# A change to a kernel

A Trainium2 kernel in raw Bass. Each change is traced through the code before it is run; then its result is given, and at the end why.

## The inputs

From the reference program:

~~~python
D_MODEL = 1024
BATCH = 1
SEQ = 256
DEPTH = 1
DEC_BATCH = 1
DEC_SEQ = 256
PAST_LEN = 128
N_MOD = 6
D_SGU = D_MODEL
CHUNK = 128
SGU_HEADS = D_SGU // 128
SGU_HEAD_DIM = D_SGU // SGU_HEADS
D_POOL = D_MODEL
POOL_WINDOWS = (2, 4, 8, 16)
POOL_GROUPS = len(POOL_WINDOWS)
POOL_GROUP_DIM = D_POOL // POOL_GROUPS
N_BRANCH = 2
D_IN = 2 * D_SGU + D_POOL + N_BRANCH * D_MODEL
N_GROUPS = 4
EXPERTS_PER_GROUP = 8
N_EXPERTS = N_GROUPS * EXPERTS_PER_GROUP
TOP_K = 2
D_EXPERT = D_MODEL // 2
EXPERT_BLOCK = 128
ALPHA = (2.0 * DEPTH) ** 0.25
BETA = (8.0 * DEPTH) ** -0.25
LN_EPS = 1e-5
kernel_name = "hybrid_sgu_pool_hmoe_encoder"
_drawn_inputs = setup_inputs
def setup_inputs(seed: int = 0) -> dict:
    key = jax.random.key(seed)
    ks = jax.random.split(key, 32)
    def nrm(k, shape, scale):
        return jax.random.normal(k, shape, jnp.float32) * scale
    L, D = DEPTH, D_MODEL
    return {
        "x_prompt": nrm(ks[0], (BATCH, SEQ, D), 1.0),
        "x_sample": nrm(ks[1], (DEC_BATCH, DEC_SEQ, D), 1.0),
        "c_prompt": nrm(ks[2], (BATCH, D), 1.0),
        "c_sample": nrm(ks[3], (DEC_BATCH, D), 1.0),
        "w_mod": nrm(ks[4], (L, D, N_MOD * D), 0.5 * D ** -0.5),
        "b_mod": nrm(ks[5], (L, N_MOD * D), 0.01),
        "w_in": nrm(ks[6], (L, D, D_IN), D ** -0.5),
        "b_in": nrm(ks[7], (L, D_IN), 0.01),
        "w_spatial": nrm(ks[8], (L, SGU_HEADS, CHUNK, CHUNK), CHUNK ** -0.5),
        "b_spatial": 1.0 + nrm(ks[9], (L, SGU_HEADS, CHUNK), 0.1),
        "sgu_g": 1.0 + nrm(ks[10], (L, D_SGU), 0.05),
        "sgu_b": nrm(ks[11], (L, D_SGU), 0.01),
        "w_pool": nrm(ks[12], (L, POOL_GROUPS, POOL_GROUP_DIM, POOL_GROUP_DIM), POOL_GROUP_DIM ** -0.5),
        "pool_scale": 1.0 + nrm(ks[13], (L, D_POOL), 0.05),
        "w_branch_a": nrm(ks[14], (L, D_SGU, D), D_SGU ** -0.5),
        "w_branch_b": nrm(ks[15], (L, D_POOL, D), D_POOL ** -0.5),
        "w_out": nrm(ks[16], (L, D, D), BETA * D ** -0.5),
        "ln1_g": 1.0 + nrm(ks[17], (L, D), 0.05),
        "ln1_b": nrm(ks[18], (L, D), 0.01),
        "w_router_group": nrm(ks[19], (L, D, N_GROUPS), D ** -0.5),
        "b_router_group": nrm(ks[20], (L, N_GROUPS), 0.01),
        "w_router_expert": nrm(ks[21], (L, D, N_EXPERTS), D ** -0.5),
        "b_router_expert": nrm(ks[22], (L, N_EXPERTS), 0.01),
        "w_exp_gate": nrm(ks[23], (L, N_EXPERTS, D, D_EXPERT), D ** -0.5),
        "w_exp_up": nrm(ks[24], (L, N_EXPERTS, D, D_EXPERT), D ** -0.5),
        "w_exp_down": nrm(ks[25], (L, N_EXPERTS, D_EXPERT, D), BETA * D_EXPERT ** -0.5),
        "ln2_g": 1.0 + nrm(ks[26], (L, D), 0.05),
        "ln2_b": nrm(ks[27], (L, D), 0.01),
    }
def setup_inputs(seed=0):
    import zlib
    import numpy as np
    out = dict(_drawn_inputs(seed))
    spreads = {}
    factors = {'b_mod': 8.0,
     'b_in': 8.0,
     'b_spatial': 8.0,
     'sgu_g': 22.994,
     'sgu_b': 64.0,
     'pool_scale': 8.0,
     'ln1_b': 5.219,
     'b_router_group': 57.491,
     'b_router_expert': 51.264,
     'ln2_b': 6.241}
    for name, (base, spread) in spreads.items():
        noise = np.random.default_rng([zlib.crc32(name.encode()), seed]).standard_normal(out[name].shape)
        drawn = base * np.exp(spread * noise) if base else spread * noise
        out[name] = __import__('jax').numpy.asarray(drawn.astype(out[name].dtype))
    for name, factor in factors.items():
        out[name] = (out[name] * factor).astype(out[name].dtype)
    return out
~~~

## The kernel

This version passes the check below. Parts that the changes do not touch are left out, as marked.

~~~python
import concourse.bass as bass
from concourse import mybir
from contextlib import ExitStack, contextmanager
D = 1024
REQ = 2
SEQ = 256
TOK = REQ * SEQ
KC = D // 128
TILES = TOK // 128
HALF = 64
D_IN = 5 * D
NEXP = 32
NGRP = 4
EPG = NEXP // NGRP
DE = D // 2
FC = DE // 128
CAP = 64
ASSIGN = 2 * TOK
FURTHER = ASSIGN // CAP
LAST_ROW = (NEXP + FURTHER) * CAP
ROUNDS = NEXP + FURTHER + 8
WINDOWS = (2, 4, 8, 16)
ALPHA = 2.0 ** 0.25
EPS = 1e-5
BIG = -3.0e38
C_ID, C_LT, C_ONE, C_SEL, C_EDGE, C_IOTA, C_END = 0, 128, 256, 384, 512, 576, 608
SEG_V, SEG_P, SEG_GB, SEG_WB, SEG_U, SEG_GA, SEG_WA, SEG_WO = range(8)
NBLK = 64
def hybrid_encoder(nc, x_prompt, x_sample, c_prompt, c_sample, w_mod, b_mod, w_in, b_in, w_spatial,
# ... lines 30 to 33 left out
    ALU, ACT, AX = mybir.AluOpType, mybir.ActivationFunctionType, mybir.AxisListType
    packed_x = nc.dram_tensor("packed_x", (ASSIGN + 8 * CAP, D), f32).ap()
    round_y = nc.dram_tensor("round_y", (ROUNDS * CAP, D), f32).ap()
    ctx = ExitStack()
    with ctx:
        base = (nc.sbuf_base + 63) // 64 * 64
        def at(name, shape, dt, off):
            return nc.alloc_sbuf_tensor_at(name, shape, dt, offset=base + off)
        def sem(name):
            return ctx.enter_context(nc.semaphore(name))
        K = 1024
        SLOT = 48 * K
# ... lines 46 to 71 left out
        cst = at("cst", [128, C_END], f32, S0)
# ... lines 73 to 87 left out
        T0 = S0 + 9728
# ... lines 89 to 91 left out
        PADW = SEQ + 16
# ... lines 93 to 101 left out
        h2 = at("h2", [128, TILES, D], f32, T0 + 8192)
        h2_t = [at(f"h2_t{i}", [128, KC, 128], f32, T0 + 24576 + 4096 * i) for i in range(2)]
        wr = at("wr", [128, KC, NGRP + NEXP], f32, T0 + 33280)
        Q0 = T0 + 34432
        br_bc = at("br_bc", [128, NGRP + NEXP], f32, Q0)
        lg = at("lg", [128, TILES, NGRP + NEXP], f32, Q0 + 160)
        onehot = at("onehot", [128, 2, TILES, NEXP], f32, Q0 + 736)
        st8 = at("st8", [128, TILES, KC, 6], f32, Q0 + 736)
        both = at("both", [128, TILES + 1, NEXP], bf16, Q0 + 1760)
        place = at("place", [128, TILES, NEXP], f32, T0)
        seltmp = at("seltmp", [128, TILES, NGRP, EPG], f32, Q0 + 2272)
        q = [at(f"q{i}", [128, TILES, EPG], f32, Q0 + 2784 + 128 * i) for i in range(7)]
        q1 = at("q1", [128, 16, TILES], f32, Q0 + 3680)
        prod = at("prod", [128, TILES, NEXP], f32, T0 + 1024)
        rounds = at("rounds", [128, 5, NEXP], f32, T0 + 1536)
        before_m = at("before_m", [128, 2, 128], bf16, T0 + 512)
        assert Q0 + 3936 + base <= nc.sbuf_usable_end
        xrows = [at(f"xrows{i}", [CAP, D], f32, T0 + 4096 * i) for i in range(3)]
        x_t = [at(f"x_t{i}", [128, KC, CAP], f32, T0 + 12288 + 2048 * i) for i in range(3)]
        sg = at("sg", [CAP, DE], f32, T0 + 18432)
        hid = at("hid", [CAP, DE], f32, T0 + 20480)
        hid_t = at("hid_t", [128, FC, CAP], f32, T0 + 22528)
        yout = [at(f"yout{i}", [128, 512], f32, o) for i, o in enumerate((T0 + 23552, S0 + 3584, S0 + 5632))]
        xrows_x = at("xrows_x", [CAP, D], f32, T0 + 25600)
        x_t_x = at("x_t_x", [128, KC, CAP], f32, T0 + 29696)
        sg_x = at("sg_x", [CAP, DE], f32, T0 + 31744)
        hid_x = at("hid_x", [CAP, DE], f32, T0 + 33792)
        hid_t_x = at("hid_t_x", [128, FC, CAP], f32, T0 + 35840)
        yout_x = at("yout_x", [128, 512], f32, T0 + 36864)
        B = [ctx.enter_context(nc.psum_tensor(f"bank{i}", [128, 512], f32)) for i in range(8)]
        Z = B[0:2]
        TR = B[2:4]
        MX = B[4:6]
        MOD = B[6]
        COL = B[7]
        ident = cst[:, C_ID:C_ID + 128]
        ones = cst[:, C_ONE:C_ONE + 128]
# ... lines 139 to 153 left out
        s_scat = sem("s_scat")
# ... lines 155 to 192 left out
        dve_tr = sem("dve_tr")
        dve_d = sem("dve_d")
        dve_dlo = sem("dve_dlo")
        dve_wplo = sem("dve_wplo")
        dve_plo = sem("dve_plo")
        dve_vln = sem("dve_vln")
        dve_a = sem("dve_a")
        dve_alo = sem("dve_alo")
        dve_m = sem("dve_m")
        dve_mlo = sem("dve_mlo")
        dve_h2 = sem("dve_h2")
        dve_rt = sem("dve_rt")
        pool_pad = sem("pool_pad")
        pool_c = sem("pool_c")
        pool_win = sem("pool_win")
        e_gu = [sem(f"e_gu{s}") for s in range(3)]
        e_dn = [sem(f"e_dn{s}") for s in range(3)]
        e_x = [sem(f"e_x{s}") for s in range(3)]
        y_st = [sem(f"y_st{s}") for s in range(3)]
        x_st = sem("x_st")
        x_first = sem("x_first")
        x_x = sem("x_x")
        m_sem = {n: sem("e_" + n) for n in ("xtr", "xt", "gum", "silu", "hid", "htr", "ht", "ym", "yo")}
        x_sem = {n: sem("x_" + n) for n in ("xtr", "xt", "gum", "silu", "hid", "htr", "ht", "ym", "yo")}
        f_g = [sem(f"f_g{i}") for i in range(TILES)]
# ... lines 218 to 228 left out
        class Chain:
            def __init__(self, e, s):
                self.e, self.s, self.base, self.n = e, s, 0, 0
            def did(self, ins):
                ins.then_inc(self.s, 1)
                self.n += 1
            def sync(self):
                self.e.wait_ge(self.s, self.base + self.n)
            @contextmanager
            def loop(self, trips, per):
                start = self.base + self.n
                with self.e.Fori(0, trips) as t:
                    self.base, self.n = start + t * per, 0
                    yield t
                    assert self.n == per, (self.n, per)
                self.base, self.n = start + trips * per, 0
        def win_cols(seg, unit):
            first = {SEG_U: 0, SEG_V: D, SEG_P: 2 * D, SEG_GA: 3 * D, SEG_GB: 4 * D}[seg] + 512 * unit
            return w_in[0, :, first:first + 512]
        def unit_source(u):
            seg, half = u // 2, u % 2
            if seg in (SEG_WB, SEG_WA, SEG_WO):
                w = {SEG_WB: w_branch_b, SEG_WA: w_branch_a, SEG_WO: w_out}[seg]
                src = w[0, :, 512 * half:512 * half + 512]
            else:
                src = win_cols(seg, half)
            return src.rearrange("(k p) n -> p k n", p=128)
        def mod_source(m):
            r, kc = m // KC, m % KC
            return w_mod[0, kc * 128:kc * 128 + 128, r * 2048:r * 2048 + 2048].rearrange("p (j n) -> p j n", j=4)
        def gate_src(w, e):
            return w[0, bass.ds(e, 1), :, :].rearrange("a (p k) n -> p (a k) n", p=128)
        @block.sync
        def _(sp):
            def load_unit(u):
                if u >= 2:
                    sp.wait_ge(dve_wlo, 4 * (u - 1))
                sp.dma_start(raw[:, u % 2, :, :], unit_source(u)).then_inc(s_w[u % 2], 16)
            def load_mod(m):
                if m - 10 >= 0:
                    sp.wait_ge(pe_mod, m - 1)
                sp.dma_start(modraw[:, m % 2, :, :], mod_source(m)).then_inc(s_m[m % 2], 16)
            sp.dma_start(cst[:, :], consts).then_inc(s_param, 16)
            sp.dma_start(prow[0:40, :], b_in[0, :].rearrange("(a n) -> a n", n=128)).then_inc(s_param, 16)
            sp.dma_start(prow[40:48, :], pool_scale[0, :].rearrange("(a n) -> a n", n=128)).then_inc(s_param, 16)
# ... lines 274 to 292 left out
            def load_gate_up(e, s):
                sp.dma_start(gate_w[s][:, :, :], gate_src(w_exp_gate, e)).then_inc(e_gu[s], 16)
                sp.dma_start(up_w[s][:, :, :], gate_src(w_exp_up, e)).then_inc(e_gu[s], 16)
            def load_down(e, s):
                sp.dma_start(down_w[s][:, :, :], gate_src(w_exp_down, e)).then_inc(e_dn[s], 16)
            def load_expert(e, s):
                load_gate_up(e, s)
                load_down(e, s)
# ... lines 301 to 307 left out
            def load_rows(e, s, off):
                half = CAP // 2
                if isinstance(e, int) and e < 3:
                    sp.dma_start(xrows[s][:, :], packed_x[bass.ds(off, CAP), :]).then_inc(e_x[s], 16)
                    return
                is_few = sp.value_load(few[0:1, bass.ds(e, 1)], min_val=0, max_val=1)
                with sp.If(is_few > 0):
                    sp.dma_start(xrows[s][0:half, :], packed_x[bass.ds(off, half), :]).then_inc(e_x[s], 16)
                with sp.If(is_few < 1):
                    sp.dma_start(xrows[s][:, :], packed_x[bass.ds(off, CAP), :]).then_inc(e_x[s], 16)
            def offset(e):
                return sp.value_load(tab[0:1, 0, bass.ds(e, 1)], min_val=0, max_val=ASSIGN)
            def next_expert(e, s):
                done = sp.value_load(tab[0:1, 2, bass.ds(e - 2, 1)], min_val=0, max_val=16)
                sp.wait_ge(m_sem["gum"], e - 2)
                sp.sem_inc(sp_go, 1)
                sp.wait_ge(x_sem["gum"], done + 1)
                sp.sem_inc(sp_go, 1)
                load_rows(e, s, offset(e))
                load_gate_up(e, s)
                sp.wait_ge(m_sem["ym"], e - 2)
                sp.sem_inc(sp_go, 1)
                sp.wait_ge(x_sem["ym"], done + 1)
                sp.sem_inc(sp_go, 1)
                load_down(e, s)
                load_further_rows(e)
            def load_further_rows(e):
                more = sp.value_load(tab[0:1, 1, bass.ds(e, 1)], min_val=0, max_val=7)
                first = sp.value_load(tab[0:1, 2, bass.ds(e, 1)], min_val=0, max_val=FURTHER)
                with sp.If(more > 0):
                    sp.wait_ge(x_sem["xtr"], first + 1)
                    sp.sem_inc(sp_go, 1)
                    sp.dma_start(xrows_x[:, :], packed_x[bass.ds(sp.snap(offset(e) + CAP), CAP), :]).then_inc(x_first, 16)
            sp.wait_ge(s_scat, 16 * 8)
            sp.wait_ge(x_st, 16)
            sp.wait_ge(dve_rt, 3)
            for e in range(3):
                load_rows(e, e, offset(e))
            for e in range(3):
                load_further_rows(e)
            with sp.Fori(0, 9) as t:
                for k in range(3):
                    next_expert(3 + 3 * t + k, k)
            next_expert(30, 0)
            next_expert(31, 1)
        @block.gpsimd
        def _(pool):
            ch = Chain(pool, pool_c)
            pool.dma_start(ws_raw[:, :, :], w_spatial[0, :, :, :].rearrange("h p q -> p h q")).then_inc(s_ws, 16)
            for j in range(4):
                for r in range(REQ):
                    pool.dma_start(modrow[32 * j + r:32 * j + r + 1, :, :],
                                   b_mod[0:1, :].rearrange("a (g j n) -> a g j n", g=3, j=4)[:, :, j, :]).then_inc(s_bmod, 16)
# ... lines 361 to 374 left out
            for n in range(8):
# ... lines 376 to 399 left out
                part, c, width = edges[-1]
                pool.tensor_tensor(part, part, cst[:, c:c + width], ALU.mult).then_inc(pool_win, 1)
            pool.wait_ge(dve_d, 8)
            pool.dma_start(sgu_bc[:, 0, :], sgu_g[0, :].partition_broadcast(128)).then_inc(s_sgu, 16)
# ... lines 404 to 420 left out
            for j in range(2):
                for i in range(TILES):
                    pool.indirect_dma_start(packed_x[0:ASSIGN, :], bass.IndirectOffsetOnAxis(pos[:, j, i:i + 1], 0),
                                            h2[:, i, :], None, bounds_check=ASSIGN - 1, oob_is_err=False).then_inc(s_scat, 16)
            pool.wait_ge(dve_rt, 3)
            def store(y, turn, done, rows):
                row = turn * CAP
                pool.dma_start(round_y[bass.ds(row, rows), 0:512], y[0:rows, :]).then_inc(done, 16)
                pool.dma_start(round_y[bass.ds(row, rows), 512:1024], y[64:64 + rows, :]).then_inc(done, 16)
            def expert(e, s):
                off = pool.value_load(tab[0:1, 0, bass.ds(e, 1)], min_val=0, max_val=ASSIGN)
                more = pool.value_load(tab[0:1, 1, bass.ds(e, 1)], min_val=0, max_val=7)
                first = pool.value_load(tab[0:1, 2, bass.ds(e, 1)], min_val=0, max_val=FURTHER)
                def load_further(r):
                    pool.wait_ge(x_sem["xtr"], first + r + 1)
                    pool.sem_inc(pool_go, 1)
                    pool.dma_start(xrows_x[:, :], packed_x[bass.ds(pool.snap(off + (r + 1) * CAP), CAP), :]).then_inc(x_x, 16)
                def store_further(r):
                    turn = pool.snap(e + 1 + first + r)
                    pool.wait_ge(x_sem["yo"], first + r + 2)
                    pool.sem_inc(pool_go, 1)
                    store(yout_x, turn, x_st, CAP)
                turn = pool.snap(first + e)
                pool.wait_ge(m_sem["yo"], e + 1)
                pool.sem_inc(pool_go, 1)
                is_few = pool.value_load(few[0:1, bass.ds(e, 1)], min_val=0, max_val=1)
                with pool.If(is_few > 0):
                    store(yout[s], turn, y_st[s], CAP // 2)
                with pool.If(is_few < 1):
                    store(yout[s], turn, y_st[s], CAP)
                with pool.If(more > 1):
                    with pool.Fori(0, more - 1) as r:
                        load_further(r + 1)
                        store_further(r)
                with pool.If(more > 0):
                    store_further(more - 1)
# ... lines 457 to 485 left out
        def _(pe):
            def mm(out, lhsT, rhs, start=True, stop=True):
                return pe.matmul(out, lhsT, rhs, start=start, stop=stop, skip_group_check=True)
# ... lines 489 to 494 left out
            def mod_unit(src, kc):
                for j in range(4):
                    x = mm(MOD[32 * j:32 * j + 2, :], silu_c[:, :, kc], src[:, j, :], start=(kc == 0), stop=(kc == KC - 1))
                x.then_inc(pe_mod, 1)
            def mod_cols(g, j):
                if j:
                    pe.wait_ge(pe_modcol, 4 * g + j)
                for k in range(4):
                    c = 4 * j + k
                    x = mm(COL[:, 2 * c:2 * c + 2], modrow[32 * j:32 * j + 2, g, 128 * k:128 * k + 128],
                           ident[32 * j:32 * j + 2, 32 * j:32 * j + 2])
                x.then_inc(pe_modcol, 1)
            def mod_units0(first, last):
                for m in range(first, last):
                    pe.wait_ge(s_m0[m % 4], 16 * (m // 4 + 1))
                    mod_unit(modraw0[:, m % 4, :, :], m)
# ... lines 511 to 537 left out
            def transposes(k, zs, trs):
                pe.wait_ge(act_z, zs)
                if trs is not None:
                    pe.wait_ge(dve_tr, trs)
                for c in range(TILES):
                    x = pe.transpose(TR[k][:, 128 * c:128 * c + 128], g32[k][:, 128 * c:128 * c + 128], ident)
                x.then_inc(pe_tr, 1)
# ... lines 545 to 631 left out
            def broadcast(vec, banks):
                for c in range(2):
                    ch_id = 2 * vec + c
                    g, j = ch_id // 4, ch_id % 4
                    x = mm(banks[c][:, :], cst[32 * j:32 * j + 2, C_SEL:C_SEL + 128], modrow[32 * j:32 * j + 2, g, :])
                x.then_inc(pe_bc, 1)
# ... lines 638 to 642 left out
            def h2_transposes(i):
                pe.wait_ge(dve_h2, i + 1)
                for hb in range(2):
                    if i:
                        pe.wait_ge(act_rt, 2 * i - 1 + hb)
                    for k in range(4):
                        kc = 4 * hb + k
                        x = pe.transpose(TR[hb][:, 128 * k:128 * k + 128], h2[:, i, 128 * kc:128 * kc + 128], ident)
                    x.then_inc(pe_rt, 1)
# ... lines 652 to 661 left out
            def count(first, last, lhsT, src, start=False, stop=False):
                w = last - first + 1
                return mm(B[1][:, NEXP * first:NEXP * (last + 1)], lhsT,
                          both[:, src:src + w, :].rearrange("p i n -> p (i n)"), start=start, stop=stop)
# ... lines 666 to 669 left out
            x.then_inc(pe_lg, 1)
            def x_transposes(rows, bank, s):
                pe.sem_inc(pe_go, 1)
                view = rows[:, :].rearrange("c (p k) -> c k p", k=KC)
                for kc in range(KC):
                    x = pe.transpose(bank[:, CAP * kc:CAP * kc + CAP], view[:, kc, :], ident[0:CAP, 0:CAP])
                x.then_inc(s["xtr"], 1)
            def gate_up(xt, s, bank, sm):
                for kc in range(KC):
                    mm(bank[0:CAP, :], xt[:, kc, :], gate_w[s][:, kc, :], start=(kc == 0), stop=(kc == KC - 1))
                    x = mm(bank[CAP:128, :], xt[:, kc, :], up_w[s][:, kc, :], start=(kc == 0), stop=(kc == KC - 1))
                x.then_inc(sm["gum"], 1)
            def h_transposes(hd, bank, sm):
                pe.sem_inc(pe_go, 1)
                view = hd[:, :].rearrange("c (p f) -> c f p", f=FC)
                for fc in range(FC):
                    x = pe.transpose(bank[:, CAP * fc:CAP * fc + CAP], view[:, fc, :], ident[0:CAP, 0:CAP])
                x.then_inc(sm["htr"], 1)
            def down(ht, s, bank, sm):
                for fc in range(FC):
                    mm(bank[0:CAP, :], ht[:, fc, :], down_w[s][:, fc, 0:512], start=(fc == 0), stop=(fc == FC - 1))
                    x = mm(bank[CAP:128, :], ht[:, fc, :], down_w[s][:, fc, 512:1024], start=(fc == 0), stop=(fc == FC - 1))
                x.then_inc(sm["ym"], 1)
            def expert(e, s, turn, last=False):
                pe.wait_ge(e_gu[s], 32 * (turn + 1))
                pe.wait_ge(m_sem["xt"], e + 1)
                gate_up(x_t[s], s, B[0], m_sem)
                if not last:
                    n = (s + 1) % 3
                    pe.wait_ge(e_x[n], 16 * (turn + 1 + (1 if n == 0 else 0)))
                    x_transposes(xrows[n], B[2], m_sem)
                pe.wait_ge(m_sem["hid"], e + 1)
                h_transposes(hid, B[3], m_sem)
                pe.wait_ge(m_sem["ht"], e + 1)
                pe.wait_ge(e_dn[s], 16 * (turn + 1))
                if not (isinstance(e, int) and e == 0):
                    pe.wait_ge(m_sem["yo"], e)
                down(hid_t, s, B[1], m_sem)
                more = pe.value_load(tab[0:1, 1, bass.ds(e, 1)], min_val=0, max_val=7)
                first = pe.value_load(tab[0:1, 2, bass.ds(e, 1)], min_val=0, max_val=16)
                def further_round(turns):
                    pe.wait_ge(x_sem["yo"], turns + 1)
                    x_transposes(xrows_x, B[6], x_sem)
                    pe.wait_ge(x_sem["xt"], turns + 1)
                    gate_up(x_t_x, s, B[4], x_sem)
                    pe.wait_ge(x_sem["hid"], turns + 1)
                    h_transposes(hid_x, B[7], x_sem)
                    pe.wait_ge(x_sem["ht"], turns + 1)
                    down(hid_t_x, s, B[5], x_sem)
                with pe.If(more > 0):
                    having = pe.value_load(tab[0:1, 3, bass.ds(e, 1)], min_val=0, max_val=FURTHER)
                    others = pe.value_load(tab[0:1, 4, bass.ds(e, 1)], min_val=0, max_val=FURTHER)
                    pe.wait_ge(x_first, 16 * (having + 1))
                    pe.sem_inc(pe_go, 1)
                    further_round(first)
                    with pe.If(more > 1):
                        with pe.Fori(1, more) as r:
                            pe.wait_ge(x_x, 16 * (others + r))
                            pe.sem_inc(pe_go, 1)
                            further_round(pe.snap(first + r))
            pe.sem_inc(x_sem["xtr"], 1)
            pe.sem_inc(x_sem["ym"], 1)
            pe.sem_inc(x_sem["gum"], 1)
            pe.wait_ge(dve_rt, 3)
            pe.wait_ge(s_scat, 16 * 8)
            for _ in range(6):
                mm(B[1][:, :], ident, cst[:, 0:512])
            pe.wait_ge(e_x[0], 16)
            x_transposes(xrows[0], B[2], m_sem)
            for k in range(3):
                expert(k, k, 0)
            with pe.Fori(1, 10) as t:
                for k in range(3):
                    expert(3 * t + k, k, t)
            expert(30, 0, 10)
            expert(31, 1, 10, last=True)
            broadcast(5, (B[0], B[2]))
        @block.scalar
        def _(act):
            def copy(out, in_, scale=1.0):
                return act.activation(out, in_, ACT.Copy, scale=scale)
            def split_hi(b):
                u = b // 4
                act.wait_ge(s_w[u % 2], 16 * (u // 2 + 1))
                if b >= 2:
                    act.wait_ge(pe_blk, b - 1)
                copy(w_hi[b % 2][:, :, :], raw[:, u % 2, :, 128 * (b % 4):128 * (b % 4) + 128]).then_inc(act_whi, 1)
            act.wait_ge(dve_pro, 1)
            act.activation(silu_c[:, :, :].rearrange("p r k -> p (r k)"), COL[:, 48:64], ACT.Silu).then_inc(act_pro, 1)
# ... lines 759 to 761 left out
            for i in range(TILES):
                act.wait_ge(pe_xt, i + 1)
                for hb in range(2):
                    src = B[2 * (i % 2) + hb][:, :].rearrange("p (k r n) -> p k r n", k=4, r=REQ)
                    copy(n_view[:, 4 * hb:4 * hb + 4, :, i, :], src).then_inc(act_nt, 1)
            split_hi(0)
            act.wait_ge(dve_aff, 1)
# ... lines 769 to 773 left out
            split_hi(1)
            def run(seg, n, evac=None):
                b = 8 * seg + n
                if evac:
                    act.wait_ge(pe_blk, b + 1)
                    evac(n, n % 2, b)
                if b + 2 < NBLK:
                    split_hi(b + 2)
            def ev_v(n, i, b):
                if b >= 2:
                    act.wait_ge(pe_tr, b - 1)
                act.activation(g32[i][:, :], Z[i][:, :], ACT.Gelu_apprx_tanh, bias=pcol[:, 8 + n:9 + n]).then_inc(act_z, 1)
            for n in range(8):
                run(SEG_V, n, ev_v)
            def d_high(n):
                act.wait_ge(dve_d, n + 1)
                if n >= 2:
                    act.wait_ge(pe_pool, 2 * (n // 2))
                copy(d_hi[:, n % 2, :], d32[n % 2][:, :]).then_inc(act_dhi, 1)
            def pool_w_high(g):
                act.wait_ge(s_wp, 16)
                if g:
                    act.wait_ge(pe_pool, 2 * g)
                copy(wp_hi[:, :, :], wp_raw[:, g, :, :]).then_inc(act_wphi, 1)
            def pool_evac(g):
                for o in range(2):
                    act.wait_ge(pe_pool, 2 * g + o + 1)
                    if g:
                        act.wait_ge(dve_plo, 2 * g + o - 1)
                    act.activation(g32[o][:, :], MX[o][:, :], ACT.Copy,
                                   scale=pcol[:, 40 + 2 * g + o:41 + 2 * g + o]).then_inc(act_pt, 1)
                    act.wait_ge(act_pt, 2 * g + o + 1)
                    copy(a_hi[:, 2 * g + o, :], g32[o][:, :]).then_inc(act_phi, 1)
            def ev_p(n, i, b):
                if n >= 2:
                    act.wait_ge(dve_d, n - 1)
                else:
                    act.wait_ge(pool_pad, 2)
                    act.wait_ge(x_st, 16)
                act.activation(zpad[i][:, :, 8:8 + SEQ], Z[i][:, :].rearrange("p (r s) -> p r s", r=REQ),
                               ACT.Identity, bias=pcol[:, 16 + n:17 + n]).then_inc(act_z, 1)
            def pool_steps(n):
                if n:
                    d_high(n - 1)
                if n == 1:
                    pool_w_high(0)
                if n >= 4 and n % 2 == 0:
                    if n == 4:
                        act.wait_ge(dve_tr, 8)
                    pool_evac(n // 2 - 2)
                    if n < 10:
                        pool_w_high(n // 2 - 1)
# ... lines 826 to 828 left out
            def sigmoid(dst, col):
                def ev(n, i, b):
                    act.activation(dst[:, n, :], Z[i][:, :], ACT.Sigmoid, bias=pcol[:, col + n:col + n + 1]).then_inc(act_z, 1)
                return ev
# ... lines 833 to 845 left out
            def a_high(n):
                act.wait_ge(dve_a, n + 1)
                copy(a_hi[:, n, :], d32[n % 2][:, :]).then_inc(act_ahi, 1)
            def ev_u(n, i, b):
                if n >= 2:
                    act.wait_ge(dve_a, n - 1)
                act.activation(g32[i][:, :], Z[i][:, :], ACT.Gelu_apprx_tanh, bias=pcol[:, n:n + 1]).then_inc(act_z, 1)
# ... lines 853 to 861 left out
            for n in range(8):
                run(SEG_WA, n)
                act.wait_ge(dve_m, n + 1)
                copy(h_hi[:, n, :], d32[n % 2][:, :]).then_inc(act_mhi, 1)
            def ev_o(n, i, b):
                act.wait_ge(pe_tr, 8 + n - 1)
                for r in range(REQ):
                    x = act.activation(g32[i][:, :].rearrange("p (i r n) -> p i r n", i=TILES, r=REQ)[:, :, r, :],
                                       Z[i][:, SEQ * r:SEQ * r + SEQ].rearrange("p (i n) -> p i n", i=TILES), ACT.Copy,
                                       scale=mod_t[:, 2, n, r:r + 1])
                x.then_inc(act_z, 1)
# ... lines 873 to 877 left out
            def root2(i):
                act.wait_ge(dve_st, 4 + i)
                act.activation(rs[:, 6, i:i + 1], rs[:, 5, i:i + 1], ACT.Sqrt).then_inc(act_sq, 1)
            root2(0)
            for i in range(TILES):
                if i + 1 < TILES:
                    root2(i + 1)
                for hb in range(2):
                    act.wait_ge(pe_rt, 2 * i + hb + 1)
                    if i >= 2:
                        act.wait_ge(pe_lg, i - 1)
                    copy(h2_t[i % 2][:, 4 * hb:4 * hb + 4, :], TR[hb][:, :].rearrange("p (k n) -> p k n", k=4)).then_inc(act_rt, 1)
            act.wait_ge(dve_st, 8)
            act.activation(q1[:, 2:6, :].rearrange("p k i -> p (k i)"), q1[:, 6:10, :].rearrange("p k i -> p (k i)"), ACT.Exp).then_inc(act_rt, 1)
            act.wait_ge(dve_st, 9)
            act.activation(q1[:, 12, :], q1[:, 11, :], ACT.Exp).then_inc(act_rt, 1)
            act.wait_ge(dve_h2, TILES)
            copy(res[:, :, :], res[:, :, :], scale=ALPHA).then_inc(act_res, 1)
            def round_(sm, banks, sgb, ht, y, n, ones, stored, count):
                act.wait_ge(sm["gum"], n + ones + 1)
                act.activation(sgb[:, :], banks[0][0:CAP, :], ACT.Silu).then_inc(sm["silu"], 1)
                act.wait_ge(sm["htr"], n + 1)
                copy(ht[:, :, :].rearrange("p f c -> p (f c)"), banks[2][:, 0:FC * CAP]).then_inc(sm["ht"], 1)
                act.wait_ge(sm["ym"], n + ones + 1)
                if count is not None:
                    act.wait_ge(stored, count)
                copy(y[:, :], banks[1][:, :]).then_inc(sm["yo"], 1)
            act.sem_inc(x_sem["yo"], 1)
            act.wait_ge(dve_rt, 3)
            def expert(e, s, turn):
                round_(m_sem, (B[0], B[1], B[3]), sg, hid_t, yout[s], e, 0, y_st[s],
                       None if isinstance(turn, int) and turn == 0 else 32 * turn)
                more = act.value_load(tab[0:1, 1, bass.ds(e, 1)], min_val=0, max_val=7)
                first = act.value_load(tab[0:1, 2, bass.ds(e, 1)], min_val=0, max_val=FURTHER)
                with act.If(more > 0):
                    with act.Fori(0, more) as r:
                        turns = act.snap(first + r)
                        round_(x_sem, (B[4], B[5], B[7]), sg_x, hid_t_x, yout_x, turns, 1, x_st, 32 * turns + 16)
            for k in range(3):
                expert(k, k, 0)
            with act.Fori(1, 10) as t:
                for k in range(3):
# ... lines 920 to 922 left out
            def root(k):
                act.wait_ge(dve_st, 10 + k)
                act.activation(rs[:, 1, 2 * k:2 * k + 2], rs[:, 0, 2 * k:2 * k + 2], ACT.Sqrt).then_inc(act_sq, 1)
            for i in range(TILES):
# ... lines 927 to 930 left out
                else:
                    copy(y_first[i][:, :], y_first[i][:, :], scale=route_w[:, 0, i:i + 1]).then_inc(f_w, 1)
            root(0)
            for i in range(2):
# ... lines 935 to 944 left out
        def _(dve):
            ch = Chain(dve, dve_c)
            def link(ins):
                ch.did(ins)
                ch.sync()
            sq = [0]
            def rstd(first, w):
                c = slice(first, first + w)
                ch.sync()
                dve.tensor_scalar(rs[:, 0, c], mv[:, c, 1], EPS, None, ALU.add).then_inc(dve_st, 1)
                sq[0] += 1
                dve.wait_ge(act_sq, sq[0])
                link(dve.reciprocal(rs[:, 2, c], rs[:, 1, c]))
                link(dve.tensor_tensor(rs[:, 3, c], rs[:, 2, c], rs[:, 2, c], ALU.mult))
                link(dve.tensor_tensor(rs[:, 3, c], rs[:, 3, c], rs[:, 0, c], ALU.mult))
                link(dve.tensor_scalar(rs[:, 3, c], rs[:, 3, c], -0.5, 1.5, ALU.mult, ALU.add))
                link(dve.tensor_tensor(rs[:, 2, c], rs[:, 2, c], rs[:, 3, c], ALU.mult))
            def stats(src, i):
                for hb in range(2):
                    ch.did(dve.bn_stats(st[:, i, hb, :], src[:, 512 * hb:512 * hb + 512]))
                ch.sync()
                ch.did(dve.bn_aggr(mv[:, i, :], st[:, i, :, :].rearrange("p a b -> p (a b)")))
# ... lines 967 to 980 left out
            def mod_rows(g, done):
                dve.wait_ge(pe_mod, 8 * (g + 1))
                for j in range(4):
                    rows = modrow[32 * j:32 * j + 2, g, :]
                    x = dve.tensor_tensor(rows, MOD[32 * j:32 * j + 2, :], rows, ALU.add)
                    if g == 0 or j == 3:
                        x.then_inc(done, 1)
            def mod_cols(g, tiles):
                n = 8 * tiles
                dve.wait_ge(pe_modcol, 4 * g + tiles)
                dve.tensor_copy(mod_t[:, 2 * g:2 * g + tiles // 2, :, :].rearrange("p v k r -> p (v k r)"), COL[:, 0:n]).then_inc(dve_col, 1)
            def split_lo(b):
                u = b // 4
                par = b % 2
                dve.wait_ge(act_whi, b + 1)
                dve.tensor_tensor(w_lo[par][:, :, :], raw[:, u % 2, :, 128 * (b % 4):128 * (b % 4) + 128],
                                  w_hi[par][:, :, :].bitcast(f32), ALU.subtract).then_inc(dve_wlo, 1)
# ... lines 998 to 1005 left out
            def h_low(kc):
                dve.tensor_tensor(h_lo[:, kc, :], n_t[:, kc, :], h_hi[:, kc, :].bitcast(f32), ALU.subtract).then_inc(dve_hlo, 1)
# ... lines 1008 to 1019 left out
            def v_rows(n):
                dve.wait_ge(pe_tr, n + 1)
                dve.tensor_copy(v_nat[:, :, 128 * n:128 * n + 128],
                                TR[n % 2][:, :].rearrange("p (c n) -> p c n", c=TILES)).then_inc(dve_tr, 1)
# ... lines 1024 to 1028 left out
            def centred(n):
                g = n // 2
                w = WINDOWS[g]
                dve.wait_ge(pool_win, n + 1)
                dve.wait_ge(act_z, 8 + n + 1)
                if n >= 2:
                    dve.wait_ge(dve_dlo, n - 1)
                dve.scalar_tensor_tensor(out=d32[n % 2][:, :].rearrange("p (r s) -> p r s", r=REQ),
                                         in0=wsum[(g + 1) % 2][:, :, 8 - w // 2:8 - w // 2 + SEQ], scalar=1.0 / w,
                                         in1=zpad[n % 2][:, :, 8:8 + SEQ], op0=ALU.mult, op1=ALU.subtract).then_inc(dve_d, 1)
            def d_low(n):
                dve.wait_ge(act_dhi, n + 1)
                dve.tensor_tensor(d_lo[:, n % 2, :], d32[n % 2][:, :], d_hi[:, n % 2, :].bitcast(f32), ALU.subtract).then_inc(dve_dlo, 1)
            def pool_w_low(g):
                dve.wait_ge(act_wphi, g + 1)
                dve.tensor_tensor(wp_lo[:, :, :], wp_raw[:, g, :, :], wp_hi[:, :, :].bitcast(f32), ALU.subtract).then_inc(dve_wplo, 1)
            def pool_low(g):
                for o in range(2):
                    dve.wait_ge(act_phi, 2 * g + o + 1)
                    dve.tensor_tensor(a_lo[:, 2 * g + o, :], g32[o][:, :], a_hi[:, 2 * g + o, :].bitcast(f32),
                                      ALU.subtract).then_inc(dve_plo, 1)
            def pool_steps(n):
                if n >= 2:
                    d_low(n - 2)
                if n >= 5 and n % 2 == 1:
                    pool_low((n - 5) // 2)
                if 1 <= n <= 8:
                    centred(n - 1)
# ... lines 1057 to 1065 left out
            def v_norm(i):
                row = v_nat[:, i, :]
                link(dve.scalar_tensor_tensor(out=row, in0=row, scalar=mv[:, i, 0:1], in1=sgu_bc[:, 0, :], op0=ALU.subtract, op1=ALU.mult))
                dve.scalar_tensor_tensor(out=row, in0=row, scalar=rs[:, 2, i:i + 1], in1=sgu_bc[:, 1, :],
                                         op0=ALU.mult, op1=ALU.add).then_inc(dve_vln, 1)
# ... lines 1071 to 1108 left out
            def a_low(n):
                dve.wait_ge(act_ahi, n + 1)
                dve.tensor_tensor(a_lo[:, n, :], d32[n % 2][:, :], a_hi[:, n, :].bitcast(f32), ALU.subtract).then_inc(dve_alo, 1)
# ... lines 1112 to 1141 left out
            def block_stats(n):
                dve.wait_ge(dve_tr, 8 + n + 1)
                for i in range(TILES):
                    ch.did(dve.bn_stats(st8[:, i, n, :], res[:, i, 128 * n:128 * n + 128]))
            dve.wait_ge(s_xres, 32)
            def residual(n):
                dve.wait_ge(pe_tr, 8 + n + 1)
                part = res[:, :, 128 * n:128 * n + 128]
                dve.scalar_tensor_tensor(out=part, in0=part, scalar=ALPHA, in1=TR[n % 2][:, :].rearrange("p (c n) -> p c n", c=TILES),
                                         op0=ALU.mult, op1=ALU.add).then_inc(dve_tr, 1)
# ... lines 1152 to 1167 left out
            def gain1(i):
                row = res[:, i, :]
                return after(0, lambda: dve.scalar_tensor_tensor(out=row, in0=row, scalar=mv[:, i, 0:1], in1=ln1_bc[:, 0, :],
                                                                 op0=ALU.subtract, op1=ALU.mult))
            def bias1(i, gained):
                row = res[:, i, :]
                return after(gained, lambda: dve.scalar_tensor_tensor(out=row, in0=row, scalar=rs[:, 2, i:i + 1], in1=ln1_bc[:, 1, :],
                                                                      op0=ALU.mult, op1=ALU.add))
            def after(mark, emit):
                if mark:
                    dve.wait_ge(dve_c, mark)
                ch.did(emit())
                return ch.n
            def variance2(i, mark):
                for hb in range(2):
                    last = after(mark, lambda: dve.bn_stats(st[:, i, hb, :], res[:, i, 512 * hb:512 * hb + 512]))
                last = after(last, lambda: dve.bn_aggr(mv2[:, i, :], st[:, i, :, :].rearrange("p a b -> p (a b)")))
                dve.wait_ge(dve_c, last)
                dve.tensor_scalar(rs[:, 5, i:i + 1], mv2[:, i, 1:2], EPS, None, ALU.add).then_inc(dve_st, 1)
            def col(k, i):
                return rs[:, k, i:i + 1]
# ... lines 1189 to 1202 left out
                if i == 0:
                    dve.wait_ge(pe_bc, 2)
                part = [slice(512 * c, 512 * c + 512) for c in range(2)]
                k = [after(0, lambda c=c: dve.scalar_tensor_tensor(out=h2[:, i, part[c]], in0=res[:, i, part[c]], scalar=mv2[:, i, 0:1],
                                                                   in1=B[4 + c][:, :], op0=ALU.subtract, op1=ALU.mult)) for c in range(2)]
                dve.wait_ge(dve_c, n)
                for c in range(2):
                    dve.wait_ge(dve_c, k[c])
                    x = dve.scalar_tensor_tensor(out=h2[:, i, part[c]], in0=h2[:, i, part[c]], scalar=col(7, i), in1=B[6 + c][:, :],
                                                 op0=ALU.mult, op1=ALU.add)
                x.then_inc(dve_h2, 1)
            ch.sync()
            dve.wait_ge(pe_lg, TILES)
            NL = NGRP + NEXP
            link(dve.tensor_tensor(lg[:, :, :], B[0][:, 0:256].rearrange("p (i n) -> p i n", i=TILES)[:, :, 0:NL],
                                   br_bc[:, :].rearrange("p (a n) -> p a n", a=1).broadcast_to([128, TILES, NL]), ALU.add))
            def iota(w):
                return cst[:, C_IOTA:C_IOTA + w].rearrange("p (a n) -> p a n", a=1).broadcast_to([128, TILES, w])
            def col(k, w):
                return q1[:, k, :].rearrange("p (i a) -> p i a", a=1).broadcast_to([128, TILES, w])
            def first_max(src, w, kmax, kidx, tmp, out):
                link(dve.tensor_reduce(q1[:, kmax, :], src, AX.X, ALU.max))
                link(dve.tensor_tensor(tmp, src, col(kmax, w), ALU.is_equal))
                link(dve.scalar_tensor_tensor(out=tmp, in0=tmp, scalar=-64.0, in1=iota(w), op0=ALU.mult, op1=ALU.add))
                link(dve.tensor_reduce(q1[:, kidx, :], tmp, AX.X, ALU.min))
                link(dve.tensor_tensor(out, tmp, col(kidx, w), ALU.is_equal))
# ... lines 1229 to 1232 left out
            first_max(lgg, NGRP, 0, 1, q[0][:, :, 0:NGRP], oh_g)
            dve.tensor_tensor(q1[:, 6:10, :].rearrange("p g i -> p i g"), lgg, col(0, NGRP), ALU.subtract).then_inc(dve_st, 1)
            link(dve.tensor_tensor(seltmp[:, :, :, :], lg[:, :, NGRP:].rearrange("p i (g e) -> p i g e", g=NGRP),
                                   oh_g.rearrange("p i (g a) -> p i g a", a=1).broadcast_to([128, TILES, NGRP, EPG]), ALU.mult))
# ... lines 1237 to 1239 left out
            first_max(q[5][:, :, :], EPG, 13, 1, q[3][:, :, :], q[6][:, :, :])
            dve.tensor_tensor(q1[:, 11, :], q1[:, 13, :], q1[:, 10, :], ALU.subtract).then_inc(dve_st, 1)
            for j, oh in enumerate((q[4], q[6])):
                for i in range(TILES):
# ... lines 1244 to 1260 left out
            link(dve.tensor_copy(cnt, totals))
            link(dve.tensor_tensor_scan(cum, ones[:, 0:NEXP], cnt, 0.0, ALU.mult, ALU.add))
            link(dve.tensor_tensor(start, cum, cnt, ALU.subtract))
            link(dve.tensor_tensor(place[:, :, :], B[1][:, 0:NEXP * TILES].rearrange("p (i n) -> p i n", i=TILES),
                                   start.rearrange("p (a n) -> p a n", a=1).broadcast_to([128, TILES, NEXP]), ALU.add))
            for j in range(2):
                link(dve.tensor_tensor(prod[:, :, :], onehot[:, j, :, :], place[:, :, :], ALU.mult))
                link(dve.tensor_reduce(q1[:, j, :], prod[:, :, :], AX.X, ALU.add))
                x = dve.tensor_copy(pos[:, j, :], q1[:, j, :])
                if j == 0:
                    link(x)
            x.then_inc(dve_rt, 1)
            further, upto, earlier = rounds[:, 0, :], rounds[:, 1, :], rounds[:, 2, :]
            link(dve.tensor_copy(tab[0:1, 0, 0:NEXP], start[0:1, :]))
            link(dve.tensor_scalar(further, cnt, float(CAP), None, ALU.is_gt))
            for k in range(2, TOK // CAP):
                link(dve.scalar_tensor_tensor(out=further, in0=cnt, scalar=float(CAP * k), in1=further, op0=ALU.is_gt, op1=ALU.add))
            link(dve.tensor_copy(tab[0:1, 1, 0:NEXP], further[0:1, :]))
            link(dve.tensor_tensor_scan(upto, ones[:, 0:NEXP], further, 0.0, ALU.mult, ALU.add))
            link(dve.tensor_tensor(earlier, upto, further, ALU.subtract))
            link(dve.tensor_copy(tab[0:1, 2, 0:NEXP], earlier[0:1, :]))
            link(dve.tensor_copy(tab[0:1, 2, NEXP:NEXP + 1], upto[0:1, NEXP - 1:NEXP]))
            link(dve.tensor_scalar(rounds[:, 3, :], further, 0.0, None, ALU.is_gt))
            link(dve.tensor_tensor_scan(rounds[:, 4, :], ones[:, 0:NEXP], rounds[:, 3, :], 0.0, ALU.mult, ALU.add))
            link(dve.tensor_tensor(rounds[:, 3, :], rounds[:, 4, :], rounds[:, 3, :], ALU.subtract))
# ... lines 1286 to 1288 left out
            link(dve.tensor_tensor(earlier, earlier, cst[:, C_IOTA:C_IOTA + NEXP], ALU.add))
            link(dve.tensor_scalar(earlier, earlier, float(CAP), None, ALU.mult))
            link(dve.tensor_tensor(place[:, :, :], B[1][:, 0:NEXP * TILES].rearrange("p (i n) -> p i n", i=TILES),
                                   earlier.rearrange("p (a n) -> p a n", a=1).broadcast_to([128, TILES, NEXP]), ALU.add))
            for j in range(2):
                link(dve.tensor_tensor(prod[:, :, :], onehot[:, j, :, :], place[:, :, :], ALU.mult))
                link(dve.tensor_reduce(q1[:, j, :], prod[:, :, :], AX.X, ALU.add))
                x = dve.tensor_copy(pos_y[:, j, :], q1[:, j, :])
                if j == 0:
                    link(x)
            x.then_inc(dve_rt, 1)
            dve.wait_ge(dve_rt, 3)
            dve.wait_ge(s_scat, 16 * 8)
            dve.wait_ge(m_sem["xtr"], 1)
            dve.tensor_copy(x_t[0][:, :, :].rearrange("p k c -> p (k c)"), B[2][:, :]).then_inc(m_sem["xt"], 1)
            def expert(e, s, last=False):
                dve.wait_ge(m_sem["silu"], e + 1)
                dve.tensor_tensor(hid[:, :], B[0][CAP:128, :], sg[:, :], ALU.mult).then_inc(m_sem["hid"], 1)
                if not last:
                    dve.wait_ge(m_sem["xtr"], e + 2)
                    dve.tensor_copy(x_t[(s + 1) % 3][:, :, :].rearrange("p k c -> p (k c)"), B[2][:, :]).then_inc(m_sem["xt"], 1)
                more = dve.value_load(tab[0:1, 1, bass.ds(e, 1)], min_val=0, max_val=7)
                first = dve.value_load(tab[0:1, 2, bass.ds(e, 1)], min_val=0, max_val=16)
                with dve.If(more > 0):
                    with dve.Fori(0, more) as r:
                        turns = dve.snap(first + r)
                        dve.wait_ge(x_sem["xtr"], turns + 2)
                        dve.tensor_copy(x_t_x[:, :, :].rearrange("p k c -> p (k c)"), B[6][:, :]).then_inc(x_sem["xt"], 1)
                        dve.wait_ge(x_sem["silu"], turns + 1)
                        dve.tensor_tensor(hid_x[:, :], B[4][CAP:128, :], sg_x[:, :], ALU.mult).then_inc(x_sem["hid"], 1)
# ... lines 1319 to 1358 left out
_INS = ["x_prompt", "x_sample", "c_prompt", "c_sample", "w_mod", "b_mod", "w_in", "b_in", "w_spatial",
# ... lines 1360 to 1379 left out
def kernel(**inputs):
# ... lines 1381 to 1386 left out
    for name in _INS:
        a = _np.ascontiguousarray(inputs[name])
        arrays[f"in_{name}"] = a
        args.append(nc.dram_tensor(f"in_{name}", a.shape, _mybir.dt.from_np(a.dtype), kind="ExternalInput").ap())
    arrays["in_consts"] = constants()
    args.append(nc.dram_tensor("in_consts", (128, C_END), _mybir.dt.float32, kind="ExternalInput").ap())
    for i in range(REQ):
        args.append(nc.dram_tensor(f"out_{i}", (1, SEQ, D), _mybir.dt.float32, kind="ExternalOutput").ap())
# ... lines 1395 to 1398 left out
~~~

## The check

Each version is built for the chip and then run in the instruction-level simulator with its race detector on. The run must end, and the outputs must be finite and agree with the reference within bounds. A version can fail by a data race, a semaphore race, a deadlock, NaN or inf, wrong values, a read of memory that it has not written, or a refusal by the build. The simulator fills memory that was never written with NaN and refuses most reads of bytes that still belong to an earlier tile.

## Change 1, to the kernel above

~~~diff
--- before.py
+++ after.py
@@ -114,16 +114,18 @@
         q1 = at("q1", [128, 16, TILES], f32, Q0 + 3680)
         prod = at("prod", [128, TILES, NEXP], f32, T0 + 1024)
         rounds = at("rounds", [128, 5, NEXP], f32, T0 + 1536)
+        slots = at("slots", [128, CAP], f32, T0 + 2176)
+        sel = [at(f"sel{j}", [128, TILES, CAP], f32, T0 + 2432 + 1024 * j) for j in range(2)]
         before_m = at("before_m", [128, 2, 128], bf16, T0 + 512)
         assert Q0 + 3936 + base <= nc.sbuf_usable_end
         xrows = [at(f"xrows{i}", [CAP, D], f32, T0 + 4096 * i) for i in range(3)]
-        x_t = [at(f"x_t{i}", [128, KC, CAP], f32, T0 + 12288 + 2048 * i) for i in range(3)]
+        x_t = [at(f"x_t{i}", [128, KC, CAP], f32, T0 + o) for i, o in enumerate((29696, 14336, 16384))]
         sg = at("sg", [CAP, DE], f32, T0 + 18432)
         hid = at("hid", [CAP, DE], f32, T0 + 20480)
         hid_t = at("hid_t", [128, FC, CAP], f32, T0 + 22528)
         yout = [at(f"yout{i}", [128, 512], f32, o) for i, o in enumerate((T0 + 23552, S0 + 3584, S0 + 5632))]
         xrows_x = at("xrows_x", [CAP, D], f32, T0 + 25600)
-        x_t_x = at("x_t_x", [128, KC, CAP], f32, T0 + 29696)
+        x_t_x = at("x_t_x", [128, KC, CAP], f32, T0 + 12288)
         sg_x = at("sg_x", [CAP, DE], f32, T0 + 31744)
         hid_x = at("hid_x", [CAP, DE], f32, T0 + 33792)
         hid_t_x = at("hid_t_x", [128, FC, CAP], f32, T0 + 35840)
@@ -202,6 +204,9 @@
         dve_mlo = sem("dve_mlo")
         dve_h2 = sem("dve_h2")
         dve_rt = sem("dve_rt")
+        dve_sel = sem("dve_sel")
+        pe_sel = sem("pe_sel")
+        act_sel = sem("act_sel")
         pool_pad = sem("pool_pad")
         pool_c = sem("pool_c")
         pool_win = sem("pool_win")
@@ -341,6 +346,7 @@
             sp.wait_ge(s_scat, 16 * 8)
             sp.wait_ge(x_st, 16)
             sp.wait_ge(dve_rt, 3)
+            sp.wait_ge(m_sem["xtr"], 1)
             for e in range(3):
                 load_rows(e, e, offset(e))
             for e in range(3):
@@ -727,15 +733,18 @@
                             pe.wait_ge(x_x, 16 * (others + r))
                             pe.sem_inc(pe_go, 1)
                             further_round(pe.snap(first + r))
+            pe.wait_ge(dve_sel, 1)
+            for i in range(TILES):
+                for c in range(2):
+                    x = mm(B[3][CAP * c:CAP * c + CAP, :], sel[0][:, i, :], h2[:, i, 512 * c:512 * c + 512],
+                           start=(i == 0), stop=(i == TILES - 1))
+            x.then_inc(pe_sel, 1)
+            pe.wait_ge(act_sel, 2)
+            x_transposes(xrows_x, B[2], m_sem)
             pe.sem_inc(x_sem["xtr"], 1)
             pe.sem_inc(x_sem["ym"], 1)
             pe.sem_inc(x_sem["gum"], 1)
             pe.wait_ge(dve_rt, 3)
-            pe.wait_ge(s_scat, 16 * 8)
-            for _ in range(6):
-                mm(B[1][:, :], ident, cst[:, 0:512])
-            pe.wait_ge(e_x[0], 16)
-            x_transposes(xrows[0], B[2], m_sem)
             for k in range(3):
                 expert(k, k, 0)
             with pe.Fori(1, 10) as t:
@@ -891,6 +900,9 @@
             act.activation(q1[:, 2:6, :].rearrange("p k i -> p (k i)"), q1[:, 6:10, :].rearrange("p k i -> p (k i)"), ACT.Exp).then_inc(act_rt, 1)
             act.wait_ge(dve_st, 9)
             act.activation(q1[:, 12, :], q1[:, 11, :], ACT.Exp).then_inc(act_rt, 1)
+            act.wait_ge(pe_sel, 1)
+            for c in range(2):
+                copy(xrows_x[:, 512 * c:512 * c + 512], B[3][CAP * c:CAP * c + CAP, :]).then_inc(act_sel, 1)
             act.wait_ge(dve_h2, TILES)
             copy(res[:, :, :], res[:, :, :], scale=ALPHA).then_inc(act_res, 1)
             def round_(sm, banks, sgb, ht, y, n, ones, stored, count):
@@ -904,6 +916,7 @@
                 copy(y[:, :], banks[1][:, :]).then_inc(sm["yo"], 1)
             act.sem_inc(x_sem["yo"], 1)
             act.wait_ge(dve_rt, 3)
+            act.wait_ge(s_scat, 16 * 8)
             def expert(e, s, turn):
                 round_(m_sem, (B[0], B[1], B[3]), sg, hid_t, yout[s], e, 0, y_st[s],
                        None if isinstance(turn, int) and turn == 0 else 32 * turn)
@@ -1212,6 +1225,8 @@
                                                  op0=ALU.mult, op1=ALU.add)
                 x.then_inc(dve_h2, 1)
             ch.sync()
+            ch.did(dve.tensor_copy(slots[:, 0:NEXP], cst[:, C_IOTA:C_IOTA + NEXP]))
+            ch.did(dve.tensor_scalar(slots[:, NEXP:CAP], cst[:, C_IOTA:C_IOTA + NEXP], float(NEXP), None, ALU.add))
             dve.wait_ge(pe_lg, TILES)
             NL = NGRP + NEXP
             link(dve.tensor_tensor(lg[:, :, :], B[0][:, 0:256].rearrange("p (i n) -> p i n", i=TILES)[:, :, 0:NL],
@@ -1270,6 +1285,11 @@
                 if j == 0:
                     link(x)
             x.then_inc(dve_rt, 1)
+            for j in range(2):
+                ch.did(dve.tensor_tensor(sel[j][:, :, :], slots[:, :].rearrange("p (a n) -> p a n", a=1).broadcast_to([128, TILES, CAP]),
+                                         q1[:, j, :].rearrange("p (i a) -> p i a", a=1).broadcast_to([128, TILES, CAP]), ALU.is_equal))
+            ch.sync()
+            dve.tensor_tensor(sel[0][:, :, :], sel[0][:, :, :], sel[1][:, :, :], ALU.add).then_inc(dve_sel, 1)
             further, upto, earlier = rounds[:, 0, :], rounds[:, 1, :], rounds[:, 2, :]
             link(dve.tensor_copy(tab[0:1, 0, 0:NEXP], start[0:1, :]))
             link(dve.tensor_scalar(further, cnt, float(CAP), None, ALU.is_gt))
@@ -1298,9 +1318,9 @@
                     link(x)
             x.then_inc(dve_rt, 1)
             dve.wait_ge(dve_rt, 3)
-            dve.wait_ge(s_scat, 16 * 8)
             dve.wait_ge(m_sem["xtr"], 1)
             dve.tensor_copy(x_t[0][:, :, :].rearrange("p k c -> p (k c)"), B[2][:, :]).then_inc(m_sem["xt"], 1)
+            dve.wait_ge(s_scat, 16 * 8)
             def expert(e, s, last=False):
                 dve.wait_ge(m_sem["silu"], e + 1)
                 dve.tensor_tensor(hid[:, :], B[0][CAP:128, :], sg[:, :], ALU.mult).then_inc(m_sem["hid"], 1)
~~~

### Trace

1. The diff, hunk by hunk.
 - Buffers: `slots` at T0+2176 (256 B); `sel[0]` at T0+2432 and `sel[1]` at T0+3456 (1024 B each). `x_t[0]` moves to T0+29696 and `x_t_x` to T0+12288.
 - Semaphores `dve_sel`, `pe_sel`, `act_sel` are added.
 - SP gains `sp.wait_ge(m_sem["xtr"], 1)` before the first row loads.
 - PE gains eight selection matmuls into B[3] and transposes `xrows_x` into B[2]. It loses the waits on `s_scat` and on `e_x[0]` at 16, and the six warm-up matmuls.
 - ACT gains two copies B[3] to `xrows_x`, and a wait on `s_scat`.
 - DVE gains the writes of `slots` and `sel`; its `s_scat` wait moves behind the copy into `x_t[0]`.

2. Bytes of the new names. `rounds` takes 5·32·4 = 640 B, T0+1536 to 2176, so `slots` ends at 2432, `sel[0]` at 3456 and `sel[1]` at 4480. `h2` starts at 8192. `place`, `before_m` and `prod` end at 1536. Among printed names that are live, nothing is shared. `xrows[0]` (0 to 4096) and `xrows[1]` (4096 to 8192) do share bytes with `sel`. Their loads follow SP's wait on `m_sem["xtr"]`, which PE reaches only after `act_sel`, hence after the matmuls that read `sel[0]`; the add that reads `sel[1]` precedes `dve_sel`. Earlier tenants of T0 sit in lines left out.

3. Values of the selection. The two writes fill `slots` with 0..31 and 32..63. Both are counted by `ch.did`, and the following `link` syncs. `q1[:, j, :]` holds the position per token for j = 0 and 1, each reduce being linked. `sel[j][p,i,n]` is therefore 1 where token (p,i) has position n. `ch.sync()` covers both before the add. Later the pos_y loop rewrites q1, after that sync. Expert 0 starts at position 0, so out[n] = Σ sel·h2 equals rows 0..63 of `packed_x`. The values agree with the old load.

4. Selection matmuls. lhsT is [128, 64], rhs [128, 512]; outputs are B[3][0:64] and B[3][64:128]. Could the two interleaved groups clear each other's bits? The PSUM page of the Trainium skill says that `first_mm` clears the bank only in the quadrants written. The halves are quadrants 0–1 and 2–3, so each group accumulates over i = 0..3 undisturbed. B[3] is TR[1]; its last printed user is ACT's `h2_t` copy, which precedes the logits, which precede `pe_lg`, which DVE awaits before `dve_sel`. All `h2` tiles were awaited by `dve_h2` in `h2_transposes`.

5. ACT copies. `act.wait_ge(pe_sel, 1)` precedes both; each reads 64 partitions and writes `xrows_x` at partitions 0..63. `xrows_x` spans 25600 to 29696, over `h2_t`, whose PE reads ended at `pe_lg` = 4. PE then waits `act_sel` at 2 and transposes, so all 64 rows and 1024 columns are written first. B[3] is written again in `h_transposes`, behind the same wait.

6. Is there a cycle? DVE reaches `dve_sel` after `pe_lg` and after ACT's Exp steps, both ahead of the new waits. PE then reaches `pe_sel`, ACT `act_sel`, PE `m_sem["xtr"]` = 1; SP's new wait is met. PE waits `dve_rt` 3 only afterwards, and DVE needs nothing from SP to get there. No cycle in the printed lines.

7. `x_t[0]` is written before `s_scat`. It spans 29696 to 31744, beyond `h2` (ending at 24576), so the scatters still reading `h2` are untouched. `x_t_x` (12288 to 14336) lies in `h2`, but its writer is in `expert`, after DVE's moved wait. `sg`, `hid_t` and `yout[0]` are written by ACT after its new `s_scat` wait; `hid` by DVE after its own. The sites that replace the removed PE wait hold.

8. Does a further load overwrite `xrows_x` under the first transposes? PE's `pe.sem_inc(x_sem["xtr"], 1)` is a sequencer increment and need not follow their completion. SP's wait on `m_sem["xtr"]`, attached to the last transpose, closes this for `x_first`. Pool's `load_further(r + 1)` starts with r = 0, so it waits for first + 2, after a real further round.

9. The removed wait `pe.wait_ge(e_x[0], 16)`. SP still runs `for e in range(3): load_rows(e, e, offset(e))`, so expert 0's 64 rows are still loaded into `xrows[0]` and raise `e_x[0]` to 16. PE waits on `e_x[n]` only inside `expert`. Expert 0 waits `e_x[1]` ≥ 16; expert 1 waits `e_x[2]` ≥ 16; expert 2 has n = 0 and waits `e_x[0]` ≥ 16·2 = 32. Who now observes the first 16 alone? No printed line.

10. Next writer of `xrows[0]`: `next_expert(3, 0)`. Before `load_rows(3, 0, ...)` it waits `m_sem["gum"]` ≥ 1 and `x_sem["gum"]` ≥ done + 1. The first is expert 0's `gate_up`, which needs `e_gu[0]` and `m_sem["xt"]` = 1. That chain now runs `xrows_x` → B[2] → `x_t[0]` and never touches `e_x[0]`. Formerly PE's wait at 16 stood ahead of it. `x_sem["gum"]` depends on further rounds, whose `x_first` and `x_x` are other DMAs' semaphores; it is already 1 from PE's increment if expert 0 has no further round.

11. Does the SP queue order the two loads? The DMA page of the Trainium skill says that two DMAs on the same engine or queue are not ordered in their writes, and that only the full completion semaphore is an order. The second load may also take 32 rows (`is_few`), which splits differently. Thus expert 0's load and expert 3's load both write `xrows[0]` with no wait between them. Nothing reads the first, yet late bytes of it could replace expert 3's.

12. Could the count at 32 mislead PE? Expert 2's wait needs all of both loads, since expert 6's load needs `m_sem["gum"]` ≥ 4, after expert 3. The threshold itself is met in only one way. Middle trip t = 5, k = 2: e = 17, wait 16·7 = 112, matching loads 0, 3, …, 18. Last: expert 29 at t = 9 waits 16·11 = 176, eleven loads up to expert 30. Counts agree, so no hang.

13. Weighing. Values, counts, space and the new chain close. What remains is the pair of unordered writes to `xrows[0]` by SP's DMAs for experts 0 and 3, caused by dropping the wait on `e_x[0]` at 16 while keeping the load. The time between them is long in practice, so wrong values are improbable. A detector that works from waits should report a data race; one that takes a single queue's DMAs as ordered would let it through. The forecast is a data race, with real doubt on that last point.

Verdict before the run: it fails with a data race (chance of passing: 38 in 100).

### Result

The version failed with a data race.

~~~text
RaceCondition: Single-core race (core 0)
WRITE(xrows0_144) without proper synchronization with prior op WRITE(xrows0_144) that updates e_x0 to 16, but this WRITE only waited on e_x0 >= 0. Both are SDMA packets (numbered per (queue, engine) ring, over the whole run, in the order their producers registered them): prior is packets on HWDGE queue of SP (qSPDynamicHW) engines 0,1,2,3,4,5,6,7,8,9,10,11,12,13,14,15 (#56 on engine 0); current is packets on HWDGE queue of SP (qSPDynamicHW) engines 0,1,2,3,4,5,6,7,8,9,10,11,12,13,14,15 (#59 on engine 0): same ring (engine 0), but no packet from #56 up to (not including) #59 carries DMB or WB,  [cut]
Prior Instruction I-276 :  SP DMACopy out=[dt.float32@xrows0_144_set:[[1024, 64], [1, 1024]], R64[SP_bcreg0_lo:SP_bcreg0_hi]] in=[dt.float32@packed_x_set:R[SP_tmp_274][[1024, 64], [1, 1024]], R64[SP_bcreg0_lo:SP_bcreg0_hi]] queue=qSPDynamicHW mode=Copy oob_is_err=True cce_op=AluOpType.bypass single_packet=False ant_dge_precooked=False  update:S[e_x0]+=16
Current Instruction I-493 :  SP DMACopy out=[dt.float32@xrows0_144_set:[[1024, 32], [1, 1024]], R64[SP_bcreg0_lo:SP_bcreg0_hi]] in=[dt.float32@packed_x_set:R[SP_tmp_491][[1024, 32], [1, 1024]], R64[SP_bcreg0_lo:SP_bcreg0_hi]] queue=qSPDynamicHW mode=Copy oob_is_err=True cce_op=AluOpType.bypass single_packet=False ant_dge_precooked=True  update:S[e_x0]+=16
~~~

## Trying a fix

Steps 9 to 11 found it: prior I-276 (64 rows, `e_x0` to 16) is expert 0's load; current I-493 (32 rows, waited `e_x0` >= 0) is expert 3's `is_few` load. SP must observe 16 first; rows 32 to 63 are still read as the first load left them. The message is cut.

~~~diff
--- before.py
+++ after.py
@@ -352,4 +352,5 @@
             for e in range(3):
                 load_further_rows(e)
+            sp.wait_ge(e_x[0], 16)
             with sp.Fori(0, 9) as t:
                 for k in range(3):
~~~

SP waits for all 16 increments of expert 0's load before it can issue expert 3's load into `xrows[0]`, so the two writes are ordered. The awaited load needs nothing later, so no cycle arises, and PE's counts from 32 stay right. `xrows[1]` and `xrows[2]` already have such waits in PE. The remaining risk is a second race that the first one hid, in the moved buffers or over left-out lines. Chance of passing: 87 in 100.

The patched version passed the check.

The run passed, so SP's wait cures the fault, and no second one showed in the simulator; the patched version was not run on a chip. "SP must observe 16 first" is too strong: a wait in PE ahead of expert 0's `gate_up` would serve too. The patch holds SP until the load lands, and keeps expert 0's load. That rows 32 to 63 need it was not tested.

## Why change 1 failed

By the DMA page of the Trainium skill, neither a shared queue nor a shared engine orders two DMAs' writes; the full completion semaphore does. Before the change, PE's wait on `e_x[0]` stood ahead of `gate_up`, whose `m_sem["gum"]` gates `next_expert(3, 0)`. By that page a chip may land late bytes of expert 0 over expert 3's rows; such a run is not shown.

The trace in hindsight. The forecast was right, and steps 9 to 11 decided it. Step 13 has no support for "The time between them is long in practice": SP issues its first row loads only after `s_scat`, `x_st` and `dve_rt` at 3, while PE's `gate_up` for expert 0 needs `dve_rt` at 3 and no longer `s_scat`, so `m_sem["gum"]` may already be 1. The result settles step 13's doubt: the detector does not take the writes of one queue's DMAs as ordered. With the one wait added, the patched version passed, which bears out the missing order that steps 9 to 11 found. In step 11, "Nothing reads the first" is false in this run: expert 3's load is the one of 32 rows, and the `x_transposes(xrows[n], B[2], m_sem)` of expert 2 reads all 64, so rows 32 to 63 are read as expert 0's load left them.

To carry over. When a change drops a wait on a DMA's semaphore but keeps the DMA, check what still waits for that DMA's full count before anything else reads or writes the bytes that it fills, even a DMA on the same queue.
